# A change to a kernel

A Trainium2 kernel in raw Bass. Each change is traced through the code before it is run; then its result is given, and at the end why.

## The inputs

From the reference program:

~~~python
D_MODEL = 1024
BATCH = 1
SEQ = 512
DEPTH = 2
N_EVEN = (DEPTH + 1) // 2
N_ODD = DEPTH // 2
D_FF = 2816
MIX_WIDTH = D_MODEL
HALF = MIX_WIDTH // 2
CONV_WIDTH = 4
RG_WIDTH = HALF
RG_BLOCKS = 8
RG_BLK = RG_WIDTH // RG_BLOCKS
RG_C = 8.0
ML_HEADS = 4
ML_DH = HALF // ML_HEADS
ML_CHUNK = 64
ML_NORM_EPS = 1e-6
RK_WIDTH = HALF
RK_HEADS = 8
RK_DH = RK_WIDTH // RK_HEADS
RK_DECAY_LORA = 32
RK_A_LORA = 32
RK_G_LORA = 64
RK_NORM_EPS = 64e-5
GLA_HEADS = 4
GLA_DK = 64
GLA_DV = HALF // GLA_HEADS
GLA_GATE_LORA = 16
GLA_TAU = 16.0
GLA_CHUNK = 64
GLA_NORM_EPS = 1e-5
DEEPNORM_ALPHA = (2.0 * DEPTH) ** 0.25
DEEPNORM_BETA = (8.0 * DEPTH) ** -0.25
LN_EPS = 1e-5
EVEN_SIZES = (RG_WIDTH, RG_WIDTH, 2 * HALF, HALF, HALF, 2 * ML_HEADS)
EVEN_IN = sum(EVEN_SIZES)
RK_SIZES = (RK_WIDTH, RK_WIDTH, RK_WIDTH, RK_DECAY_LORA, RK_A_LORA, RK_G_LORA)
RK_IN = sum(RK_SIZES)
GLA_SIZES = (GLA_HEADS * GLA_DK, GLA_HEADS * GLA_DK, HALF, GLA_GATE_LORA, HALF)
GRID_W = 64
NA_KH = 8
def setup_inputs(seed=0):
    out = dict(first_inputs(seed))
    for name, value in second_inputs(seed + 1).items():
        if name != "x":
            out[name + "_2"] = value
    return out
def setup_inputs(seed=0):
    import zlib
    import numpy as np
    out = dict(_drawn_inputs(seed))
    spreads = {}
    factors = {'mem_norm_g_2': 2.716}
    for name, (base, spread) in spreads.items():
        noise = np.random.default_rng([zlib.crc32(name.encode()), seed]).standard_normal(out[name].shape)
        drawn = base * np.exp(spread * noise) if base else spread * noise
        out[name] = __import__('jax').numpy.asarray(drawn.astype(out[name].dtype))
    for name, factor in factors.items():
        out[name] = (out[name] * factor).astype(out[name].dtype)
    return out
~~~

## The kernel

This version passes the check below. Parts that the changes do not touch are left out, as marked.

~~~python
from contextlib import ExitStack, nullcontext
import numpy as np
import concourse.bass as bass
from concourse import mybir
from dataclasses import dataclass
F32 = mybir.dt.float32
F32R = mybir.dt.float32r
ALU = mybir.AluOpType
ACT = mybir.ActivationFunctionType
AX_X = mybir.AxisListType.X
P = 128
S = 512
D = 1024
KT = D // P
DEPTH = 2
DFF = 2816
FT = DFF // P
# ... lines 18 to 35 left out
    def __init__(self, sem, base=PRIME):
        self.sem, self.base = sem, base
    def at(self, n):
        return self.base + n
# ... lines 40 to 62 left out
    at = 0
# ... lines 64 to 113 left out
    at, out = 0, {}
# ... lines 115 to 123 left out
        at = start[name]
# ... lines 125 to 164 left out
    def wait(self, n=None):
# ... lines 166 to 186 left out
def program(nc, t):
# ... lines 188 to 191 left out
    with ctx:
        def sb(name, shape, dt=F32, scope=ctx):
            return scope.enter_context(nc.sbuf_tensor(name, shape, dt))
# ... lines 195 to 202 left out
        X = sb("X", [P, KT, S])
# ... lines 204 to 206 left out
        stats = sb("stats", [P, 2, S])
# ... lines 208 to 211 left out
        bank = [ctx.enter_context(nc.psum_tensor(f"bank{b}", [P, S], F32)) for b in range(8)]
        const = {name: consts[:, n, :] if n < 2 else mixer_consts[:, n - 2, :] for n, name in enumerate(const_names)}
        def col(name, n=0):
            return cols[:, col_at[name] + n:col_at[name] + n + 1]
# ... lines 216 to 224 left out
        half_psum, half_shifted, half_centred, half_squared, half_part, half_means, half_var, half_rstd = (
# ... lines 226 to 229 left out
        lead_scaled, lead_shifted, var_ready = signal("lead_scaled"), signal("lead_shifted"), signal("var_ready")
# ... lines 231 to 293 left out
        def linear(pe, out, s, at, kts, hi, lo, first=True, last=True, group=True):
            wh, wl = (w_hi[:, s, :], w_lo[:, s, :]) if isinstance(s, int) else s
            for n, k in enumerate(kts):
# ... lines 297 to 299 left out
                mm = pe.matmul(out, wl[:, w], hi(k), start=False, stop=last and n == len(kts) - 1,
                               skip_group_check=not group)
# ... lines 302 to 318 left out
        with stage_block() as block:
            @block.sync
            def _(sp):
# ... lines 322 to 324 left out
                for q in range(4):
                    sp.dma_start(quarter(raw[:, 0, :], q), quarter(t["weights"][0], q)).then_inc(first_raw[q], 16)
                    for k in (2 * q, 2 * q + 1):
                        sp.dma_start(X[:, k, :], t["x"][:, k, :]).then_inc(x_loaded[k], 16)
# ... lines 329 to 348 left out
        norm = [None]
        HS = S // 2
        halves = (slice(0, HS), slice(HS, S))
        def early_hi(act, nb, c, v):
            act.wait_ge(raw_loaded[c % 2], (c // 2 + 1) * 16)
            act.wait_ge(chunk_used.sem, PRIME + nb.gone)
            act.activation(nb.early[v][0], raw[:, c % 2, :], ACT.Copy).then_inc(hi_ready.sem, 1)
        def early_lo(dve, nb, c, v):
            dve.wait_ge(hi_ready.sem, PRIME + c + 1)
            dve.tensor_tensor(nb.early[v][1], raw[:, c % 2, :], nb.early[v][0].bitcast(F32),
                              ALU.subtract).then_inc(lo_ready.sem, 1)
# ... lines 360 to 365 left out
        def lead_vector(dve, n0):
            nb = norm[0]
            def centre(t, k):
                x = X[:, k, halves[t]]
                dve.tensor_tensor(x, x, bank[7 - t][:, 0:HS], ALU.subtract).then_inc(lead_shifted.sem, 1)
            def scale(t, k):
# ... lines 372 to 378 stand in the diff
                for k in range(KT):
                    if k + 1 < KT:
                        centre(t, k + 1)
                    if k == 0:
                        dve.wait_ge(half_rstd[nb.p].sem, half_rstd[nb.p].at(2 * t + 2))
# ... lines 384 to 400 stand in the diff
                    bias = col("ln_b", (nb.layer * 3 + nb.which) * KT + k)
                    act.wait_ge(lead_scaled.sem, lead_scaled.at(q + 1))
                    act.activation(x_hi[:, k, halves[t]], x, ACT.Identity, bias=bias).then_inc(x_ready.sem, 1)
                    act.activation(x, x, ACT.Identity, bias=bias).then_inc(rounded.sem, 1)
                    if t == 0:
                        if k == 0:
                            square_half(act, nb, 1, 0)
                        elif k == 4:
                            square_half(act, nb, 1, 1)
                        elif k == 7:
                            half_square(act, nb, 1)
                            half_scale(act, nb, 1)
            third_hi(act, n0 + 2)
# ... lines 414 to 421 stand in the diff
                                   ALU.subtract).then_inc(split_ready.sem, 1)
        def lead_tensor(pe, n0):
            nb = norm[0]
            pe.wait_ge(lo_ready.sem, PRIME + n0 + 1)
            for t in range(2):
                xt, yt = (lambda k: x_hi[:, k, halves[t]]), (lambda k: x_lo[:, k, halves[t]])
                for k in range(KT):
                    pe.wait_ge(split_ready.sem, split_ready.at(t * KT + k + 1))
                    for v in range(2):
                        mm = linear(pe, bank[v][:, halves[t]], nb.early[0], (v * KT + k) * P, [k], xt, yt, first=k == 0,
# ... lines 432 to 442 left out
        def whole_lead_scalar(act):
            for k in range(KT):
# ... lines 445 to 449 left out
                act.activation(x_hi[:, k, :], X[:, k, :], ACT.Copy).then_inc(rounded.sem, 1)
# ... lines 451 to 482 left out
        SHIFT = 4
        BEFORE = 6
        def shift_tensor(pe, acc, shift=SHIFT):
            if norm[0] is None:
                pe.wait_ge(loads_done, 48)
            pe.wait_ge(zsum_ready.sem, zsum_ready.at(shift - 1))
            pe.matmul(bank[6][:, :], const["mean_d"], acc, start=True, stop=True).then_inc(mean_ready.sem, 1)
        def centre_vector(dve, n, scale, b, before=BEFORE, shift=SHIFT):
            dve.scalar_tensor_tensor(out=X[:, n, :], in0=b[:, :], scalar=scale, in1=X[:, n, :],
# ... lines 492 to 496 left out
            for k in range(before) if n == before - 1 else [n]:
                dve.wait_ge(z_ready.sem, z_ready.at(k + 1))
                dve.scalar_tensor_tensor(out=X[:, k, :], in0=bank[6][:, :], scalar=-float(KT / shift), in1=X[:, k, :],
                                         op0=ALU.mult, op1=ALU.add).then_inc(centred.sem, 1)
        def square_scalar(act, k, accq, sq):
# ... lines 502 to 504 left out
            act.activation(sq[:, k % 2, :] if k else accq, X[:, k, :], ACT.Square).then_inc(square_ready.sem, 1)
        def half_sums(pe, nb, t):
            b = bank[7 - t]
            if t == 0:
                pe.wait_ge(part_ready.sem, part_ready.at(KT - 3))
# ... lines 510 to 518 stand in the diff
            pe.matmul(b[:, 0:HS], const["mean_d"], X[:, KT - 1, halves[t]], start=False, stop=True, skip_group_check=True)
            pe.wait_ge(half_squared[nb.p].sem, half_squared[nb.p].at(2 * t + 2))
            pe.matmul(b[:, HS:S], const["mean_d"], nb.sq[:, 1, halves[t]], start=False, stop=True,
                      skip_group_check=True).then_inc(half_means[nb.p].sem, 1)
        def half_tiles(pe, nb, tiles, hi, lo, first, c=None):
            part = lambda f, t: (lambda k: f(k)[:, halves[t]])
            for v, (s, at, ks) in enumerate(tiles):
                if c is not None:
                    pe.wait_ge(lo_ready.sem, PRIME + c + v + 1)
                linear(pe, bank[nb.banks[v]][:, 0:HS], s, at, ks, part(hi, 0), part(lo, 0), first=first, last=True,
                       group=False).then_inc(half_psum[nb.p].sem, 1)
            half_sums(pe, nb, 0)
            for v, (s, at, ks) in enumerate(tiles):
                pe.wait_ge(half_centred[nb.p].sem, half_centred[nb.p].at(v + 1))
                out, n = bank[nb.banks[v]][:, HS:S], 3
                mm = linear(pe, out, s, at, ks[:n], part(hi, 1), part(lo, 1), first=first, last=False, group=False)
                if v == 0:
                    half_stats(pe, nb, 0)
                mm = linear(pe, out, s, at + n * P, ks[n:], part(hi, 1), part(lo, 1), first=False, last=True, group=False)
                if nb.used[v] is None:
                    mm.then_inc(half_psum[nb.p].sem, 1)
                else:
                    mm.then_inc(chunk_used.sem, 1)
        def half_shift(dve, nb, shift=SHIFT):
            for k in (KT - 2, KT - 1):
                dve.scalar_tensor_tensor(out=X[:, k, :], in0=bank[6][:, :], scalar=-float(KT / shift), in1=X[:, k, :],
                                         op0=ALU.mult, op1=ALU.add).then_inc(half_shifted[nb.p].sem, 1)
        def half_residual(dve, nb, t, v):
            x = X[:, KT - 2 + v, halves[t]]
            if t == 0:
                dve.wait_ge(half_shifted[nb.p].sem, half_shifted[nb.p].at(v + 1))
                dve.wait_ge(half_psum[nb.p].sem, half_psum[nb.p].at(v + 1))
            elif nb.used[v] is None:
                dve.wait_ge(half_psum[nb.p].sem, half_psum[nb.p].at(3))
            else:
                dve.wait_ge(chunk_used.sem, PRIME + nb.used[v] + 1)
            dve.scalar_tensor_tensor(out=x, in0=bank[nb.banks[v]][:, halves[t]], scalar=nb.scale, in1=x,
                                     op0=ALU.mult, op1=ALU.add).then_inc(half_centred[nb.p].sem, 1)
        def half_variance(dve, nb, t):
            var = half_var[nb.p]
            dve.wait_ge(var.sem, var.at(2 * t + 1))
            dve.tensor_tensor(stats[:, 0, halves[t]], bank[7 - t][:, HS:S], stats[:, 1, halves[t]],
                              ALU.subtract).then_inc(var.sem, 1)
        def square_half(act, nb, t, v):
            act.wait_ge(half_centred[nb.p].sem, half_centred[nb.p].at(2 * t + v + 1))
            if t == 0:
                act.wait_ge(square_used.sem, square_used.at(KT - 4 + v))
            act.activation(nb.sq[:, v, halves[t]], X[:, KT - 2 + v, halves[t]], ACT.Square)\
                .then_inc(half_squared[nb.p].sem, 1)
        def half_part_sum(pool, nb, t):
            if t == 0:
                pool.wait_ge(part_ready.sem, part_ready.at(KT - 3))
                pool.wait_ge(square_used.sem, square_used.at(KT - 3))
            pool.wait_ge(half_centred[nb.p].sem, half_centred[nb.p].at(2 * t + 1))
            acc, accq = nb.acc[:, halves[t]], nb.accq[:, halves[t]]
            pool.tensor_tensor(acc, acc, X[:, KT - 2, halves[t]], ALU.add).then_inc(half_part[nb.p].sem, 1)
            pool.wait_ge(half_squared[nb.p].sem, half_squared[nb.p].at(2 * t + 1))
            pool.tensor_tensor(accq, accq, nb.sq[:, 0, halves[t]], ALU.add).then_inc(half_part[nb.p].sem, 1)
# ... lines 577 to 588 stand in the diff
                pool.wait_ge(zsum_ready.sem, zsum_ready.at(k - 1))
                pool.tensor_tensor(acc, acc if k > 1 else X[:, 0, :], X[:, k, :], ALU.add).then_inc(zsum_ready.sem, 1)
            for k in range(1, n):
                pool.wait_ge(centred.sem, centred.at(k + 1))
                pool.wait_ge(part_ready.sem, part_ready.at(k - 1))
                pool.tensor_tensor(acc, acc if k > 1 else X[:, 0, :], X[:, k, :], ALU.add).then_inc(part_ready.sem, 1)
                pool.wait_ge(square_ready.sem, square_ready.at(k + 1))
                pool.wait_ge(square_used.sem, square_used.at(k - 1))
# ... lines 597 to 603 stand in the diff
            n1 = n0 + FT
            c_next[0] = n1 + 2 * KT
            scope = ExitStack()
            with scope:
# ... lines 608 to 612 left out
                acc, accq, sq = prod[:, 0, :], prod[:, 1, :], silu
                hi, lo = x_parts()
                joined = norm[0] is not None
                lead_tiles = 2 * KT if joined else KT
                c6 = n1 + 2 * KT - 4
                nb = Boundary(l, which, 0.5 / ALPHA, (4, 5), (c6 + 2, c6 + 3), acc, accq, sq, 1 - norm[0].p if joined else 0,
                              tuple((wide(g_hi, k), wide(g_lo, k)) for k in (FH, FH + 4)), c6 + 2, True)
                with stage_block(True) as block:
# ... lines 621 to 625 left out
                    def _(pe):
# ... lines 627 to 639 left out
                        def down(i, v, first=False):
                            for u in range(2):
# ... lines 642 to 645 left out
                                linear(pe, bank[4 + v][:, :], s, 0, range(FH * u, FH * u + FH), g_tile(g_hi, first),
                                       g_tile(g_lo, first), first=u == 0, last=u == 1).then_inc(chunk_used.sem, 1)
# ... lines 648 to 669 left out
                    def _(act):
# ... lines 671 to 697 left out
                        for j in range(2 * BEFORE, 2 * KT - 1):
                            split2(j // 2, j % 2)
                            if j == 2 * BEFORE:
# ... lines 701 to 709 stand in the diff
                        def rest(i, u):
                            j = i * 2 + u
                            dve.wait_ge(act_ready.sem, act_ready.at(1) + j)
# ... lines 713 to 736 left out
                            centre_vector(dve, n, 0.5 / ALPHA, bank[4 + n % 2])
                        split2(BEFORE, 0)
                        half_shift(dve, nb)
# ... lines 740 to 747 stand in the diff
                            j = i * 2 + u
                            pool.wait_ge(rounded.sem, rounded.at(lead_tiles + 1) + j)
                            pool.tensor_tensor(g_lo[:, j, :], prod[:, u, :], g_hi[:, j, :].bitcast(F32),
# ... lines 751 to 756 left out
                        sums_pool(pool, acc, accq, sq, KT - 2)
                        half_part_sum(pool, nb, 0)
# ... lines 759 to 761 left out
            norm[0] = nb
        def part_of_output(pe, c0, i, kts, first):
            j, v = divmod(i, 2)
            c = c0 + j
            return linear(pe, bank[i][:, :], c % 2, (v * KT + kts[0]) * P, kts, *x_parts(), first=first, last=not first,
                          group=False)
        def mixer_out(l, begun, rest, ready):
# ... lines 769 to 772 left out
            with scope:
                nm = f"o{stage_no[0]}_"
                sq = sb(nm + "sq", [P, 2, S], F32, scope)
                sums = sb(nm + "sums", [P, 2, S], F32, scope)
                sb(nm + "below", [P, 14 * 256], F32, scope)
                early_his = sb(nm + "early_hi", [P, 2, CHUNK], F32R, scope)
                sb(nm + "between", [P, 28 * 256], F32, scope)
                early_los = sb(nm + "early_lo", [P, 2, CHUNK], F32R, scope)
# ... lines 781 to 784 left out
                with stage_block(True) as block:
# ... lines 786 to 810 left out
                    def _(act):
# ... lines 812 to 815 left out
                        for k in range(KT - 2):
                            square_scalar(act, k, accq, sq)
                            if k in (2, 4):
                                early_hi(act, nb, n0 + n + k // 2 - 1, k // 2 - 1)
                        for v in range(2):
                            square_half(act, nb, 0, v)
                    @block.vector
                    def _(dve):
                        split = ahead(split_lo, dve, n0, n, 1)
                        for j in range(n - 1):
                            if begun - 1 <= j < 2:
                                split(j // 2, j % 2)
                            for v in range(2):
                                if v == 0:
                                    dve.wait_ge(psum_ready.sem, psum_ready.at(j + 1))
                                else:
                                    dve.wait_ge(chunk_used.sem, PRIME + n0 + j + 1)
# ... lines 833 to 846 stand in the diff
                        dve.tensor_tensor(acc[:, halves[0]], acc[:, halves[0]], X[:, KT - 2, halves[0]], ALU.add)\
                            .then_inc(half_part[nb.p].sem, 1)
                        half_residual(dve, nb, 0, 1)
                        early_lo(dve, nb, n0 + n + 1, 1)
                    @block.gpsimd
                    def _(pool):
                        pool.wait_ge(z_ready.sem, z_ready.at(2))
                        pool.tensor_tensor(acc, X[:, 0, :], X[:, 1, :], ALU.add).then_inc(zsum_ready.sem, 1)
                        for k in range(1, KT - 2):
                            pool.wait_ge(square_ready.sem, square_ready.at(k + 1))
                            pool.wait_ge(square_used.sem, square_used.at(k - 1))
                            pool.tensor_tensor(accq, accq, sq[:, k % 2, :], ALU.add).then_inc(square_used.sem, 1)
                        pool.wait_ge(square_used.sem, square_used.at(KT - 3))
                        pool.wait_ge(half_squared[nb.p].sem, half_squared[nb.p].at(1))
                        pool.tensor_tensor(accq[:, halves[0]], accq[:, halves[0]], sq[:, 0, halves[0]], ALU.add)\
                            .then_inc(half_part[nb.p].sem, 1)
            end_stage(psum_ready=n - 1, **{**EARLY, "zsum_ready": 1})
            norm[0] = nb
# ... lines 865 to 871 left out
                def at(kb, *shape, rows=P):
                    n = int(np.prod(shape))
                    ap = arena[0:rows, kb * 256:kb * 256 + n]
                    return ap.rearrange("p (a b) -> p a b", b=shape[-1])
# ... lines 876 to 1106 left out
        def mlstm(at, U, QK, O, VT, fr, ucol):
# ... lines 1108 to 1112 left out
            sq, rs = at(32, 2, S), at(36, 2, S)
# ... lines 1114 to 1286 left out
        def odd_mixer(l):
            n0 = c_next[0]
            c_next[0] = n0 + ODD_TILES // 2
            with ExitStack() as scope:
                arena = sb("odd_arena", [P, 99 * 256], F32, scope)
                def at(kb, *shape, rows=P):
                    n = int(np.prod(shape))
                    ap = arena[0:rows, int(kb * 256):int(kb * 256) + n]
                    return ap if len(shape) == 1 else ap.rearrange("p (a b) -> p a b", b=shape[1])
                RK = at(0, 13, S)
# ... lines 1297 to 1303 left out
        def gla(n0, at, RK, one_less, OG, lora, scan_reset):
# ... lines 1305 to 1323 left out
            with stage_block(True) as block:
# ... lines 1325 to 1487 left out
                def _(dve):
# ... lines 1489 to 1496 left out
                    def shift(j):
                        dve.wait_ge(chunk_used.sem, PRIME + n0 + j + 1)
                        for v in range(2):
# ... lines 1500 to 1505 left out
                            last = dve.scalar_tensor_tensor(
# ... lines 1507 to 1591 left out
        def rwkv_features(n0, at, RK, one_less, KD, BI, BV, GO, last, masks, kappa, lora, reset):
# ... lines 1593 to 1601 left out
            with stage_block() as block:
# ... lines 1603 to 1649 left out
                def _(act):
# ... lines 1651 to 1671 left out
                    for k in range(4):
# ... lines 1673 to 1677 left out
                        act.activation(bonus_in[k], A[:, k, :], ACT.Identity, scale=col("rk_k_a", k),
                                       bias=one_less[:, 13 + k:14 + k]).then_inc(rows_ready.sem, 1)
# ... lines 1680 to 1695 left out
                def _(dve):
                    ch = Chain(dve, dve_chain)
                    def early(k):
                        r, key, sq = RK[:, k, :], RK[:, 4 + k, :], bonus_in[k]
# ... lines 1700 to 1746 left out
        def rwkv_solve(at, KD, BI, TT, low, OG, GO):
# ... lines 1748 to 1752 left out
            sq, rs = at(88, 2, S), at(92, 2, S)
            H4 = 4
            with stage_block() as block:
# ... lines 1756 to 1783 left out
                def _(act):
# ... lines 1785 to 1796 left out
                    def gain(h):
# ... lines 1798 to 1850 left out
        def rwkv_chunks(at, RK, KD, BI, BV, TT, last, strict, incl, lora):
# ... lines 1852 to 1870 left out
            with stage_block() as block:
                @block.tensor
                def _(pe):
# ... lines 1874 to 1955 left out
                    def output(b):
# ... lines 1957 to 1959 left out
                        for h in TURNS:
                            pe.matmul(o(h, slice(0, P)), VT[:, cells(h)], A2[:, h, :], start=h % 4 == 0, stop=False,
                                      skip_group_check=True)
                        for h in TURNS:
                            pe.matmul(o(h, slice(0, P)), SA[:, cells(h)], A1[:, h, :], start=False, stop=False,
                                      skip_group_check=True)
# ... lines 1966 to 1989 left out
                def _(act):
# ... lines 1991 to 2000 left out
                    def norm_(b):
                        sq, rs = RK[:, 0:4, tokens(b)], RK[:, 4:8, tokens(b)]
# ... lines 2003 to 2134 left out
        sum_tile, FACTOR = stats[:, 0, :], stats[:, 1, :]
        post = [None]
        SPLIT = KT - 2
        def of_next(gain, l, k):
            return col(gain, l * KT + k)
        def next_vector(dve, work, gain, l, acc, n0):
            ln, nb = post[0] is None, post[0] or norm[0]
            def centre(t, k):
                x = X[:, k, halves[t]]
                dve.tensor_tensor(x, x, bank[7 - t][:, 0:HS], ALU.subtract).then_inc(lead_shifted.sem, 1)
            def scale(t, k):
# ... lines 2146 to 2155 stand in the diff
                dve.wait_ge(y_ready.sem, y_ready.at(t * KT + k + 1))
                dve.tensor_tensor(x, x, work[:, k, halves[t]], ALU.add).then_inc(x_ready.sem, 1)
            def low(t, k):
                h = halves[t]
                dve.wait_ge(rounded.sem, rounded.at(t * KT + k + 1))
                dve.scalar_tensor_tensor(out=x_lo[:, k, h], in0=X[:, k, h], scalar=of_next(gain, l, k),
# ... lines 2162 to 2167 stand in the diff
                elif not ln:
                    dve.wait_ge(half_rstd[nb.p].sem, half_rstd[nb.p].at(2 * t + 2))
                first(t, 0)
                for k in range(KT + (2 if gain else 0)):
                    if k + 1 < KT:
                        first(t, k + 1)
                    if ln and k == 0:
                        dve.wait_ge(half_rstd[nb.p].sem, half_rstd[nb.p].at(2 * t + 2))
                    if k < KT:
                        second(t, k)
                    if gain and k >= LAG:
                        low(t, k - LAG)
                    if ln and t == 0 and k == KT:
                        half_variance(dve, nb, 1)
                    if t == 0 and k == (0 if ln else 2):
# ... lines 2183 to 2189 stand in the diff
            for k in range(1, KT):
                dve.wait_ge(square_ready.sem, square_ready.at(KT + k + 1))
                dve.wait_ge(square_used.sem, square_used.at(k - 1))
# ... lines 2193 to 2195 left out
        def next_scalar(act, work, gain, l, acc, n0):
            ln, nb = post[0] is None, post[0] or norm[0]
            def squares(t):
# ... lines 2199 to 2210 stand in the diff
                    x, q = X[:, k, halves[t]], t * KT + k
                    if ln:
                        act.wait_ge(lead_scaled.sem, lead_scaled.at(q + 1))
                        act.activation(x, x, ACT.Identity, bias=col("ln_b", (nb.layer * 3 + nb.which) * KT + k))\
                            .then_inc(x_ready.sem, 1)
                    if gain:
                        act.wait_ge(x_ready.sem, x_ready.at(q + 1))
                        act.activation(x_hi[:, k, halves[t]], x, ACT.Copy, scale=of_next(gain, l, k)).then_inc(rounded.sem, 1)
                    if t == 0:
                        if k == (0 if ln else 1):
                            (square_half if ln else post_square)(act, nb, 1, 0)
                        elif k == 4:
                            (square_half if ln else post_square)(act, nb, 1, 1)
                        elif k == 6:
                            if ln:
# ... lines 2226 to 2228 left out
                        elif k == 7 and ln:
                            half_scale(act, nb, 1)
                if gain:
# ... lines 2232 to 2234 left out
            if gain:
                act.wait_ge(raw_loaded[n0 % 2], (n0 // 2 + 2) * 16)
                act.wait_ge(chunk_used.sem, PRIME + n0 + (1 if nb.early[0] is None else -1))
                act.activation(w_hi[:, n0 % 2, :], raw[:, n0 % 2, :], ACT.Copy).then_inc(hi_ready.sem, 1)
        def next_tensor(pe, acc, n0):
            ln, nb = post[0] is None, post[0] or norm[0]
# ... lines 2241 to 2267 left out
                        pe.matmul(bank[7][:, :], const["mean_d"], acc, start=True, stop=True).then_inc(mean_ready.sem, 1)
# ... lines 2269 to 2286 left out
        def finish_scalar(act, work, n, b, squares=0, used=0):
            if n:
                act.wait_ge(square_used.sem, square_used.at(used + n - 1))
            act.activation(FACTOR if n else sum_tile, b[:, :], ACT.Square).then_inc(square_ready.sem, 1)
# ... lines 2291 to 2297 left out
        def post_tiles(pe, nb, tiles, hi, lo, first, c=None, used=0):
            part = lambda f, t: (lambda k: f(k)[:, halves[t]])
            n = 4
            for v, (s, at, ks) in enumerate(tiles):
# ... lines 2302 to 2305 left out
                if v == 1:
                    pe.wait_ge(square_used.sem, square_used.at(used + SPLIT - 1))
                    for t in range(2):
                        mm = pe.matmul(bank[7 - t][:, 0:HS], const["mean_d"], sum_tile[:, halves[t]], start=True, stop=False,
                                       skip_group_check=True)
                    mm.then_inc(half_part[nb.p].sem, 1)
                linear(pe, out, s, at + n * P, ks[n:], part(hi, 0), part(lo, 0), first=False, last=True, group=False)\
                    .then_inc(half_psum[nb.p].sem, 1)
            for v, (s, at, ks) in enumerate(tiles):
                pe.wait_ge(half_centred[nb.p].sem, half_centred[nb.p].at(v + 1))
# ... lines 2316 to 2319 left out
                mm = linear(pe, out, s, at + n * P, ks[n:], part(hi, 1), part(lo, 1), first=False, last=True, group=False)
                if nb.used[v] is None:
                    mm.then_inc(half_psum[nb.p].sem, 1)
                else:
                    mm.then_inc(chunk_used.sem, 1)
        def post_stats(pe, nb, t):
            pe.wait_ge(half_squared[nb.p].sem, half_squared[nb.p].at(2 * t + 2))
            b = bank[7 - t][:, 0:HS]
            pe.matmul(b, const["mean_d"], sum_tile[:, halves[t]], start=False, stop=False, skip_group_check=True)
            pe.matmul(b, const["mean_d"], FACTOR[:, halves[t]], start=False, stop=True, skip_group_check=True)\
                .then_inc(half_means[nb.p].sem, 1)
        def post_square(act, nb, t, v):
            if t == 0:
                act.wait_ge(half_psum[nb.p].sem, half_psum[nb.p].at(v + 1))
                act.wait_ge(half_part[nb.p].sem, half_part[nb.p].at(1))
            elif nb.used[v] is None:
                act.wait_ge(half_psum[nb.p].sem, half_psum[nb.p].at(3))
            else:
                act.wait_ge(chunk_used.sem, PRIME + nb.used[v] + 1)
            act.activation((sum_tile, FACTOR)[v][:, halves[t]], bank[nb.banks[v]][:, halves[t]], ACT.Square)\
                .then_inc(half_squared[nb.p].sem, 1)
        def post_copy(dve, nb, t, v):
            work = nb.early[2]
            dve.wait_ge(half_squared[nb.p].sem, half_squared[nb.p].at(2 * t + v + 1))
            dve.tensor_copy(work[:, SPLIT + v, halves[t]], bank[nb.banks[v]][:, halves[t]]).then_inc(half_centred[nb.p].sem, 1)
        def post_factor(act, nb, t):
            f, done = FACTOR[:, halves[t]], half_rstd[nb.p]
# ... lines 2347 to 2353 stand in the diff
        M = 256
        SCALE = 64.0 ** -0.5
        def attention(l, work):
# ... lines 2357 to 2368 left out
        def project_qkv(l, n0, n, nkv, Q, KM, VM, o_hi, o_lo, work, factor):
            with ExitStack() as scope:
# ... lines 2371 to 2379 left out
                with stage_block(True) as block:
                    @block.sync
                    def _(sp):
                        for j in range(n + nkv):
# ... lines 2384 to 2387 left out
                            elif j == 2:
                                sp.wait_ge(x_ready.sem, x_ready.at(2 * KT))
                                sp.dma_start(x_kept, X[:, :, :]).then_inc(x_stored.sem, 16)
# ... lines 2391 to 2449 left out
                    def _(dve):
                        split = ahead(split_lo, dve, n0, n + nkv, 1)
                        next_vector(dve, work, "g_pre_mix_2", l, acc, n0)
                        for j in range(n + nkv):
# ... lines 2454 to 2466 left out
                            if j == APPLY - 1:
                                dve.wait_ge(scale_ready.sem, scale_ready.at(4))
                                for k in range(KT):
                                    dve.scalar_tensor_tensor(out=msq[:, k, :], in0=mem[:, k, :], scalar=col("mem_norm_g_2", k),
                                                             in1=mfac[:, :], op0=ALU.mult, op1=ALU.mult)\
# ... lines 2472 to 2479 stand in the diff
                            pool.tensor_tensor(msq[:, 0, :], msq[:, 0, :], msq[:, k, :], ALU.add).then_inc(part_ready.sem, 1)
                        for k in range(KT):
                            pool.wait_ge(floor_ready.sem, floor_ready.at(k + 1))
# ... lines 2483 to 2490 left out
        def attend(l, Q, KM, VM, o_hi, o_lo, work, factor):
# ... lines 2492 to 2502 left out
            ident = const["identity"]
# ... lines 2504 to 2521 left out
            with ExitStack() as scope:
# ... lines 2523 to 2529 left out
                bias = [flat(work[:, 6:8, :])[:, 0:768], flat(stats[:, :, :])[:, 0:768]]
# ... lines 2531 to 2555 left out
                with stage_block() as block:
# ... lines 2557 to 2589 left out
                    def _(pe):
                        def gate_steps(lo_, hi_):
                            for q in range(lo_, hi_):
# ... lines 2593 to 2599 left out
                                mm = linear(pe, bank[6 + k % 2][:, :], c % 2, (k % 2 * KT + kt) * P, [kt], hi, lo,
                                            first=kt == 0, last=kt == KT - 1)
# ... lines 2602 to 2651 left out
                        def values(p):
# ... lines 2653 to 2656 left out
                            for j in range(n):
                                for r in range(2):
                                    if kind == "d":
                                        v = VB[:, 0, j, half[r]] if j < 4 else VB[:, j - 3, y, half[r]]
                                        out, first, last = slice(0, P), j == 0, j == n - 1
                                    else:
                                        at = 64 * (2 * hp + r)
                                        v = VA[:, 4 * y + j, at:at + 64] if kind == "a" else VM[:, j % 2, at:at + 64]
                                        out, first, last = slice(j // 2 * P, j // 2 * P + P), j % 2 == 0, j % 2 == 1
# ... lines 2666 to 2943 left out
        def conv_ffn(l, work):
# ... lines 2945 to 2947 left out
            with ExitStack() as scope:
# ... lines 2949 to 2960 left out
                with stage_block(True) as block:
# ... lines 2962 to 3003 left out
                    def _(act):
                        split = ahead(split_hi, act, n0, FT, 1)
                        def half_taps(i, u):
                            j = i * 2 + u
                            for n, (out, off, signal_) in enumerate(((ca, 0, conv_a), (cb, FT, conv_b))):
                                act.wait_ge(signal_.sem, signal_.at(1) + j * 2)
                                act.activation(out[:, u, :], bank[2 * u + n][:, :], ACT.Identity,
                                               bias=ccol("conv_b_2", l * 2 * FT + off + j),
# ... lines 3012 to 3160 left out
        at = 64 * (b % 2)
# ... lines 3162 to 3164 left out
def lay_out_rpb(rpb):
    tile, first = np.arange(4), np.array([0, 8, 24, 32])
    c, r, kc, kr = np.ogrid[:16, :8, :32, :8]
    parts = []
    for n in tile:
        col, key = 16 * n + c, first[n] + kc
        start = np.clip(col - 8, 0, 48)
        seen = np.broadcast_to((key >= start) & (key < start + 16), (16, 8, 32, 8))
        at = np.broadcast_to(kr - r + 7, seen.shape), np.where(seen, key - col + 15, 0)
# ... lines 3174 to 3212 left out
~~~

## The check

Each version is built for the chip and then run in the instruction-level simulator with its race detector on. The run must end, and the outputs must be finite and agree with the reference within bounds. A version can fail by a data race, a semaphore race, a deadlock, NaN or inf, wrong values, a read of memory that it has not written, or a refusal by the build. The simulator fills memory that was never written with NaN and refuses most reads of bytes that still belong to an earlier tile. The race detector takes semaphore waits and drains, with what follows from them, as order. Queue order serves between TensorE's matmuls and transposes, except in the row-tile case below; on another engine it does not order a compute instruction's write after an earlier compute instruction's read, whatever the distance. It also counts as data races, when nothing orders them, two engines on one PSUM bank and 32-partition quadrant, reads included; two matmuls from different row tiles of one tiling mode into one bank and quadrant; and two Pool instructions in which different Q7 cores both read or both write the same 16 partitions, the cores being counted from each operand's start partition. A wait on an engine's compute instruction covers its earlier compute instructions. Most reads of SBUF or PSUM bytes last written under another tensor's name are refused, padding included.

## Change 1, to the kernel above

~~~diff
--- before.py
+++ after.py
@@ -372,7 +372,9 @@
                 x = X[:, k, halves[t]]
                 dve.wait_ge(lead_shifted.sem, lead_shifted.at(t * KT + k + 1))
                 dve.scalar_tensor_tensor(out=x, in0=x, scalar=col("ln_g", (nb.layer * 3 + nb.which) * KT + k),
-                                         in1=stats[:, 0, halves[t]], op0=ALU.mult, op1=ALU.mult).then_inc(lead_scaled.sem, 1)
+                                         in1=rstd_of(t), op0=ALU.mult, op1=ALU.mult).then_inc(lead_scaled.sem, 1)
+            if nb.one_early:
+                early_lo(dve, nb, n0 + 1, 1)
             for t in range(2):
                 half_variance(dve, nb, t)
                 centre(t, 0)
@@ -384,17 +386,15 @@
                     scale(t, k)
                     if t == 0 and k == 0:
                         half_residual(dve, nb, 1, 0)
-                    elif t == 0 and k == 2 and nb.one_early:
-                        early_lo(dve, nb, n0 + 1, 1)
                     elif t == 0 and k == 4:
                         half_residual(dve, nb, 1, 1)
             third_lo(dve, n0 + 2)
         def lead_scalar(act, n0):
             nb = norm[0]
+            if nb.one_early:
+                early_hi(act, nb, n0 + 1, 1)
             half_square(act, nb, 0)
             half_scale(act, nb, 0)
-            if nb.one_early:
-                early_hi(act, nb, n0 + 1, 1)
             for t in range(2):
                 for k in range(KT):
                     x, q = X[:, k, halves[t]], t * KT + k
@@ -414,8 +414,6 @@
         def lead_pool(pool):
             nb = norm[0]
             for q in range(2 * KT):
-                if q == 2:
-                    half_part_sum(pool, nb, 1)
                 k, t = q % KT, halves[q // KT]
                 pool.wait_ge(rounded.sem, rounded.at(q + 1))
                 pool.tensor_tensor(x_lo[:, k, t], X[:, k, t], x_hi[:, k, t].bitcast(F32),
@@ -510,9 +508,16 @@
                 pe.wait_ge(square_used.sem, square_used.at(KT - 3))
             else:
                 pe.wait_ge(half_centred[nb.p].sem, half_centred[nb.p].at(4))
-            pe.wait_ge(half_part[nb.p].sem, half_part[nb.p].at(2 * t + 2))
+            if t == 0:
+                pe.wait_ge(half_part[nb.p].sem, half_part[nb.p].at(2))
             pe.matmul(b[:, 0:HS], const["mean_d"], nb.acc[:, halves[t]], start=True, stop=False, skip_group_check=True)
             pe.matmul(b[:, HS:S], const["mean_d"], nb.accq[:, halves[t]], start=False, stop=False, skip_group_check=True)
+            if t == 1:
+                pe.matmul(b[:, 0:HS], const["mean_d"], X[:, KT - 2, halves[1]], start=False, stop=False,
+                          skip_group_check=True)
+                pe.wait_ge(half_squared[nb.p].sem, half_squared[nb.p].at(3))
+                pe.matmul(b[:, HS:S], const["mean_d"], nb.sq[:, 0, halves[1]], start=False, stop=False,
+                          skip_group_check=True)
         def half_stats(pe, nb, t):
             b = bank[7 - t]
             pe.wait_ge(half_centred[nb.p].sem, half_centred[nb.p].at(2 * t + 2))
@@ -577,12 +582,14 @@
         def half_square(act, nb, t):
             act.wait_ge(half_means[nb.p].sem, half_means[nb.p].at(t + 1))
             act.activation(stats[:, 1, halves[t]], bank[7 - t][:, 0:HS], ACT.Square).then_inc(half_var[nb.p].sem, 1)
+        def rstd_of(t):
+            return bank[7 - t][:, HS:S]
         def half_scale(act, nb, t):
-            rstd, var, done = stats[:, 0, halves[t]], half_var[nb.p], half_rstd[nb.p]
+            log, var, done = stats[:, 0, halves[t]], half_var[nb.p], half_rstd[nb.p]
             act.wait_ge(var.sem, var.at(2 * t + 2))
-            act.activation(rstd, rstd, ACT.Ln, bias=col("eps_deepnorm")).then_inc(done.sem, 1)
+            act.activation(log, log, ACT.Ln, bias=col("eps_deepnorm")).then_inc(done.sem, 1)
             act.wait_ge(done.sem, done.at(2 * t + 1))
-            act.activation(rstd, rstd, ACT.Exp, scale=-0.5).then_inc(done.sem, 1)
+            act.activation(rstd_of(t), log, ACT.Exp, scale=-0.5).then_inc(done.sem, 1)
         def sums_pool(pool, acc, accq, sq, n=KT - 1, shift=SHIFT):
             for k in range(1, shift):
                 pool.wait_ge(z_ready.sem, z_ready.at(k + 1))
@@ -597,7 +604,7 @@
                 pool.tensor_tensor(accq, accq, sq[:, k % 2, :], ALU.add).then_inc(square_used.sem, 1)
         EARLY = dict(zsum_ready=SHIFT - 1, mean_ready=1, centred=KT - 2, square_ready=KT - 2, square_used=KT - 3,
                      part_ready=KT - 3, z_ready=KT - 2)
-        LATE = dict(half_psum=2, half_shifted=2, half_centred=4, half_squared=4, half_part=4, half_means=2, half_var=4,
+        LATE = dict(half_psum=2, half_shifted=2, half_centred=4, half_squared=4, half_part=2, half_means=2, half_var=4,
                     half_rstd=4)
         def swiglu(l, which):
             n0 = c_next[0]
@@ -701,9 +708,9 @@
                                 for k in range(BEFORE):
                                     square_scalar(act, k, accq, sq)
                         act.preload_act_table_set(LOG_EXP)
+                        square_half(act, nb, 0, 0)
                         early_hi(act, nb, n1 + 2 * KT, 0)
-                        for v in range(2):
-                            square_half(act, nb, 0, v)
+                        square_half(act, nb, 0, 1)
                     @block.vector
                     def _(dve):
                         split = ahead(split_lo, dve, n0, FT, 1)
@@ -740,8 +747,8 @@
                         split2(BEFORE, 1)
                         split2(BEFORE + 1, 0)
                         half_residual(dve, nb, 0, 0)
+                        half_residual(dve, nb, 0, 1)
                         early_lo(dve, nb, n1 + 2 * KT, 0)
-                        half_residual(dve, nb, 0, 1)
                     @block.gpsimd
                     def _(pool):
                         def body(i, u):
@@ -833,14 +840,15 @@
                                 centre_vector(dve, 2 * j + v, 1.0 / ALPHA, bank[2 * (j % 2) + v], 4, 2)
                                 if (j, v) == (1, 1):
                                     split(1, 0)
+                                if (j, v) == (1, 1):
+                                    half_shift(dve, nb, 2)
                                 for k in {3: (1, 2, 3), 4: (4,), 5: (5,)}.get(2 * j + v, ()):
                                     dve.wait_ge(centred.sem, centred.at(k + 1))
                                     dve.wait_ge(part_ready.sem, part_ready.at(k - 1))
                                     dve.tensor_tensor(acc, acc if k > 1 else X[:, 0, :], X[:, k, :], ALU.add)\
                                         .then_inc(part_ready.sem, 1)
-                            if j == 1:
-                                early_lo(dve, nb, n0 + n, 0)
-                        half_shift(dve, nb, 2)
+                                if (j, v) == (2, 0):
+                                    early_lo(dve, nb, n0 + n, 0)
                         half_residual(dve, nb, 0, 0)
                         dve.wait_ge(part_ready.sem, part_ready.at(KT - 3))
                         dve.wait_ge(half_centred[nb.p].sem, half_centred[nb.p].at(1))
@@ -2146,10 +2154,10 @@
                 x = X[:, k, halves[t]]
                 dve.wait_ge(lead_shifted.sem, lead_shifted.at(t * KT + k + 1))
                 dve.scalar_tensor_tensor(out=x, in0=x, scalar=col("ln_g", (nb.layer * 3 + nb.which) * KT + k),
-                                         in1=stats[:, 0, halves[t]], op0=ALU.mult, op1=ALU.mult).then_inc(lead_scaled.sem, 1)
+                                         in1=rstd_of(t), op0=ALU.mult, op1=ALU.mult).then_inc(lead_scaled.sem, 1)
             def gained(t, k):
                 z = work[:, k, halves[t]]
-                dve.scalar_tensor_tensor(out=z, in0=z, scalar=of_next(nb.gain, nb.layer, k), in1=FACTOR[:, halves[t]],
+                dve.scalar_tensor_tensor(out=z, in0=z, scalar=of_next(nb.gain, nb.layer, k), in1=rstd_of(t),
                                          op0=ALU.mult, op1=ALU.mult).then_inc(y_ready.sem, 1)
             def residual(t, k):
                 x = X[:, k, halves[t]]
@@ -2162,6 +2170,8 @@
                                          in1=x_hi[:, k, h].bitcast(F32), op0=ALU.mult,
                                          op1=ALU.subtract).then_inc(split_ready.sem, 1)
             first, second = (centre, scale) if ln else (gained, residual)
+            if ln and nb.one_early and gain:
+                early_lo(dve, nb, n0 + 1, 1)
             for t in range(2):
                 if ln and t == 0:
                     half_variance(dve, nb, t)
@@ -2183,7 +2193,7 @@
                         (half_residual if ln else post_copy)(dve, nb, 1, 0)
                     elif t == 0 and k == (4 if ln else 5):
                         (half_residual if ln else post_copy)(dve, nb, 1, 1)
-                    elif t == 0 and k == 3 and nb.one_early and gain:
+                    elif t == 0 and k == 3 and nb.one_early and gain and not ln:
                         early_lo(dve, nb, n0 + 1, 1)
             if not gain:
                 return
@@ -2199,12 +2209,14 @@
                 for k in range(KT):
                     act.activation((work[:, k, :] if k else acc)[:, halves[t]], X[:, k, halves[t]], ACT.Square)\
                         .then_inc(square_ready.sem, 1)
+            if nb.one_early and gain and ln:
+                early_hi(act, nb, n0 + 1, 1)
             if ln:
                 half_square(act, nb, 0)
                 half_scale(act, nb, 0)
             else:
                 post_factor(act, nb, 0)
-            if nb.one_early and gain:
+            if nb.one_early and gain and not ln:
                 early_hi(act, nb, n0 + 1, 1)
             for t in range(2):
                 for k in range(KT):
@@ -2347,7 +2359,7 @@
             act.wait_ge(half_means[nb.p].sem, half_means[nb.p].at(t + 1))
             act.activation(f, bank[7 - t][:, 0:HS], ACT.Ln, bias=col("eps_rms")).then_inc(done.sem, 1)
             act.wait_ge(done.sem, done.at(2 * t + 1))
-            act.activation(f, f, ACT.Exp, scale=-0.5).then_inc(done.sem, 1)
+            act.activation(rstd_of(t), f, ACT.Exp, scale=-0.5).then_inc(done.sem, 1)
         FINISH = dict(square_ready=SPLIT, square_used=SPLIT - 1, z_ready=SPLIT)
         POST = dict(half_psum=2, half_centred=4, half_squared=4, half_part=1, half_means=2, half_rstd=4)
         QA, KA, QB, KB, QM, VALUES_A, VALUES_B = 0, 3, 6, 9, 12, 14, 17
@@ -2472,8 +2484,6 @@
                                         .then_inc(weight_ready.sem, 1)
                     @block.gpsimd
                     def _(pool):
-                        if post[0] is None:
-                            half_part_sum(pool, norm[0], 1)
                         for k in range(1, KT):
                             pool.wait_ge(weight_arg.sem, weight_arg.at(k + 1))
                             pool.wait_ge(part_ready.sem, part_ready.at(k - 1))
~~~

### Trace

1. The hunks, in order.
- `lead_vector.scale`: `in1` goes from `stats[:, 0, halves[t]]` to `rstd_of(t)`; `early_lo` moves to the head of the stage.
- `lead_scalar`: `early_hi` moves before `half_square(act, nb, 0)`.
- `lead_pool`: `half_part_sum(pool, nb, 1)` is removed.
- `half_sums`: the `half_part` wait stays for t = 0 only; t = 1 gains two matmuls into `bank[6]` and a `half_squared.at(3)` wait.
- `rstd_of(t)` is `bank[7 - t][:, HS:S]`; the Exp of `half_scale` writes there.
- `LATE`: `half_part` 4 to 2.
- `swiglu`, ScalarE: order `square_half(0,0)`, `early_hi`, `square_half(0,1)`.
- `swiglu`, VectorE: `half_residual(0,1)` before `early_lo`.
- `mixer_out`, VectorE: `half_shift` moves to (j, v) = (1, 1), `early_lo` to (2, 0).
- `next_vector`: `scale` and `gained` read `rstd_of(t)`; `early_lo` at the head when `ln`.
- `next_scalar`: `early_hi` at the head when `ln`.
- `post_factor`: the Exp writes `rstd_of(t)`.
- `project_qkv`, Pool: `half_part_sum` is removed.

2. Legality. `HS` = 256, so `rstd_of(t)` is 256 fp32 columns in bank 7 (t = 0) or bank 6 (t = 1). ScalarE writes a 4-byte dtype, which PSUM takes. `scale` has `in0=x` in SBUF, a pointer scalar from `cols`, and one PSUM tensor input; `gained` likewise with `z` from `work`. No Pool instruction gets a PSUM operand. The operands are legal.

3. Is the data itself ordered? For t = 0 with `ln`: `half_stats` writes bank 7 and raises `half_means` to `at(1)`. `half_square` waits for it, reads `bank[7][:, 0:HS]` and raises `half_var` to `at(1)`. `half_variance` waits `var.at(1)`, reads `bank[7][:, HS:S]` and raises `var` to `at(2)`. `half_scale` waits `var.at(2)`; Ln raises `half_rstd` to `at(1)`; the Exp waits for that, overwrites `bank[7][:, HS:S]` and raises it to `at(2)`. `scale(0, 0)` follows `dve.wait_ge(half_rstd[nb.p].sem, half_rstd[nb.p].at(2 * t + 2))`. Write after read and read after write on those columns are both covered.

4. Is the bank as a whole kept to one engine at a time? The Trainium skill, "PSUM — Partial Sum Buffer", states that two engines on one bank and quadrant collide even on disjoint columns, and the check counts this as a data race. The VectorE stream of `lead_vector` for t = 0:
- `half_variance(dve, nb, 0)`: reads bank 7, `var` to `at(2)`.
- `centre(0, 0)`: `dve.tensor_tensor(x, x, bank[7 - t][:, 0:HS], ALU.subtract)`, reads bank 7 on all 128 partitions, increments `lead_shifted` only.
- k = 0: `centre(0, 1)`, reads bank 7 again; only then the wait on `half_rstd.at(2)`.
- k = 1 to 6: `centre(0, k + 1)` come after that wait; k = 7 has no `centre`.

So two reads, `centre(0, 0)` and `centre(0, 1)`, stand between the `var.at(2)` increment and the `half_rstd.at(2)` wait.

5. Does anything order the Exp against those two? The ScalarE stream of `lead_scalar`: possibly `early_hi` (waits on `raw_loaded`, `chunk_used`), `half_square(0)` (`half_means.at(1)`), `half_scale(0)` (`var.at(2)`, `done.at(1)`), then `act.activation(rstd_of(t), log, ACT.Exp, scale=-0.5)`. The latest VectorE instruction known to ScalarE is `half_variance`; a wait on it covers earlier VectorE instructions, not the two later `centre` calls. ScalarE first waits on `lead_scaled.at(1)` after the Exp, and never on `lead_shifted` here. In the other direction, the two `centre` calls precede VectorE's wait on the Exp. The diff adds no wait in either stream. In the passing code the Exp wrote `stats` in SBUF and ScalarE's last touch of bank 7 was `half_square`, closed by `var.at(1)`. Now a ScalarE write to bank 7, columns 256 to 511, and VectorE reads of bank 7, columns 0 to 255, in all four quadrants, are unordered.

6. The same for t = 1. ScalarE runs `half_square(act, nb, 1)` and `half_scale(act, nb, 1)` at k = 7 of t = 0. VectorE runs `half_variance(dve, nb, 1)` (`var.at(3)` to `at(4)`), `centre(1, 0)`, `centre(1, 1)` on `bank[6][:, 0:HS]`, then waits `half_rstd.at(4)`. The Exp into `bank[6][:, HS:S]` waits `var.at(4)` and `done.at(3)`. The same unordered pair appears on bank 6. `next_vector` with `ln` repeats it: `first(t, 0)` and `first(t, 1)` are `centre` and precede the `half_rstd` wait.

7. The case without `ln`. `post_factor` reads `bank[7 - t][:, 0:HS]` after `half_means`, and VectorE waits `half_rstd.at(2 * t + 2)` before `first(t, 0)` = `gained`. No VectorE read of that bank precedes the wait in the printed lines. Whether later TensorE writes to banks 6 and 7 (`bank[7][:, :]` in `next_tensor`) follow the new reads in `scale` and `gained` depends on lines 2241 to 2267, which are left out.

8. `half_sums` for t = 1. The waits that leave with `half_part_sum(pool, nb, 1)` are `half_centred.at(3)` and `half_squared.at(3)`. TensorE waits `half_centred.at(4)`, which covers `half_residual(1, 0)` writing `X[:, 6, halves[1]]`, and `half_squared.at(3)` covers `nb.sq[:, 0, halves[1]]`. `acc` and `accq` were finished under the `part_ready.at(5)` and `square_used.at(5)` waits of t = 0. The first matmul has `start=True` and clears the bits of bank 6; the second overwrites columns 256 to 511; the new two accumulate. The sums equal the old ones. `centre(1, ·)` rewrites tile 6 only after `var.at(3)`, which follows `half_means.at(2)`.

9. Counts. `half_part` gets two increments per layer-norm boundary: from `half_part_sum(pool, nb, 0)` in `swiglu`, or one VectorE and one Pool increment in `mixer_out`. `LATE` says 2 and the sole wait at such a boundary is `at(2)`, the full count.

10. `early_hi` at the head waits for `raw_loaded` and `chunk_used` at `PRIME + nb.gone` = `c6 + 2`, taking the `Boundary` argument as `gone`; the field order is left out. The same `chunk_used` wait was met in the previous stage by `early_hi(act, nb, n1 + 2 * KT, 0)`. `early_lo` waits on `hi_ready`, raised by ScalarE's first instruction. No cycle follows from the printed lines.

11. `mixer_out`. `half_shift` at (1, 1) follows `centre_vector` with n = 3 = `before - 1`, where the bank 6 reads begin; it writes X tiles 6 and 7 and is closed by `half_shifted.at(v + 1)` in `half_residual`. `early_lo` at (2, 0) waits on `early_hi` at ScalarE's k = 2, which needs tile 2 centred at n = 3, already issued. Earlier readers of tiles 6 and 7 lie in lines left out. In `swiglu`, `early_hi` now follows `square_half(0, 0)`, needing `half_centred.at(1)`, issued before `early_lo`.

12. Weighing. The unordered pair of steps 4 to 6 exists on every schedule, since no semaphore links the Exp's write to `centre(t, 0)` and `centre(t, 1)`. It is met at the first layer-norm boundary, on bank 7. The build should accept the operands, and no printed line gives a deadlock or bad read earlier. The run is expected to stop on a PSUM bank conflict between ScalarE and VectorE.

Verdict before the run: it fails with a data race (chance of passing: 4 in 100).

### Result

The version failed with a data race.

~~~text
PsumBankConflict: PSUM bank conflict (core 0): Activation WRITE(bank7) and the earlier DVE READ(bank7) both use PSUM bank 7, partitions 0-31, and nothing orders them: the earlier instruction is DVE instruction #84 and engine Activation is only synchronized with DVE instructions through #82.
Prior Instruction I-2432 : DVE TensorTensor out=[dt.float32@X_set+512:[[4096, 128], [1, 256]]] in=[dt.float32@X_set+512:[[4096, 128], [1, 256]], dt.float32@bank7_set:[[512, 128], [1, 256]]] op=AluOpType.subtract  update:S[lead_shifted]++1
Current Instruction I-2242 : ACT Activation wait:S[half_rstd0]>=5 out=[dt.float32@bank7_set+256:[[512, 128], [1, 256]]] in=[dt.float32@stats_set:[[1024, 128], [1, 256]], 0, -0.5, 0] func=ActivationFunctionType.Exp  update:S[half_rstd0]++1
~~~

## Trying a fix

Steps 4 and 5 found it. DVE #84, on `X` offset 512, is `centre(0, 1)` reading bank 7; Activation, synchronized through #82, writes `rstd_of(0)` after `half_rstd0` >= 5. `half_scale` must wait for both early centres of each half, covering bank 6 and `next_vector` too.

~~~diff
--- before.py
+++ after.py
@@ -590,4 +590,5 @@
             act.activation(log, log, ACT.Ln, bias=col("eps_deepnorm")).then_inc(done.sem, 1)
             act.wait_ge(done.sem, done.at(2 * t + 1))
+            act.wait_ge(lead_shifted.sem, lead_shifted.at(t * KT + 2))
             act.activation(rstd_of(t), log, ACT.Exp, scale=-0.5).then_inc(done.sem, 1)
         def sums_pool(pool, acc, accq, sq, n=KT - 1, shift=SHIFT):
~~~

The wait for `lead_shifted.at(t * KT + 2)` puts both early `centre` reads before the Exp; the other six follow VectorE's `half_rstd` wait. Later increments are ordered behind that wait too. VectorE reaches both centres without needing the Exp, so no cycle appears; before t = 1, `low` likely needs only `rounded` counts raised earlier. The remaining risk is a later owner of banks 6 and 7 in left-out lines, which the longer life of the factor may meet. Chance of passing: 77 in 100.

The patched version passed the check.

The pass confirms that `lead_shifted.at(t * KT + 2)` orders both early `centre` reads before the Exp and that no later user of banks 6 and 7 conflicts; the patched version was not run on a chip. The patch cures the fault and keeps every hunk. It gives up the overlap of the Exp with those two reads. The `low` and later-owner remarks guessed at left-out lines. The bank 6 half was not tested alone.

## Why change 1 failed

The rule, in the check and in the Trainium skill, "PSUM — Partial Sum Buffer": two engines must not use one bank and quadrant at once, disjoint columns included. That page measures an error status and mostly wrong data in colliding reads, while a write that collides only with a read landed intact; so on a chip the `centre` reads are at risk. Before the change, the Exp wrote `stats` in SBUF.

The trace in hindsight. Steps 4 and 5 decided it, and they hold.

The bank 6 twin of step 6 was not run to failure; the patched version waits for it as well. Step 7 rested on left-out lines: the pass settles it in the simulator for `scale` and `gained`, both still on banks 7 and 6. Step 10 guessed the `Boundary` field order and step 11 left earlier readers of tiles 6 and 7 open; the patched version keeps both orders and passed, so neither brought a fault that the check finds.

To carry over. When an engine's output moves from SBUF into free columns of a PSUM bank, list every access by another engine to that bank in the same quadrants, before and after the write and its new reads, and find the wait that orders each. Here the gap lay between the increment that ScalarE waits on and VectorE's wait on the result. Between two engines, disjoint columns give no protection within one bank and quadrant.
